# A change to a kernel

A Trainium2 kernel in Tile. Each change is traced through the code before it is run; then its result is given, and at the end why.

## The inputs

From the reference program:

~~~python
D_MODEL = 1024
BATCH = 1
SEQ = 512
DEPTH = 2
CHUNK = 64
N_MIXERS = 2
N_LAYERS_A = (DEPTH + N_MIXERS - 1) // N_MIXERS
N_LAYERS_B = DEPTH // N_MIXERS
CONV_A_WIDTH = 31
CONV_B_WIDTH = 3
N_GROUPS = 4
EXPERTS_PER_GROUP = 8
N_EXPERTS = N_GROUPS * EXPERTS_PER_GROUP
TOP_K = 2
D_EXPERT = D_MODEL // 2
ROUTE_BLOCK = 128
ALPHA = (2.0 * DEPTH) ** 0.25
BETA = (8.0 * DEPTH) ** -0.25
LN_EPS = 1e-5
kernel_name = "hybrid_conv_hmoe_deepnorm_adaln"
_drawn_inputs = setup_inputs
def setup_inputs(seed: int = 0) -> dict:
    key = jax.random.key(seed)
    ks = jax.random.split(key, 26)
    D, F = D_MODEL, D_EXPERT
    nrm = lambda k, shape, s: jax.random.normal(k, shape, jnp.float32) * s
    return {
        "x": nrm(ks[0], (BATCH, SEQ, D), 1.0),
        "c": nrm(ks[1], (BATCH, D), 1.0),
        "ada_w": nrm(ks[2], (DEPTH, D, 6 * D), 0.5 * D ** -0.5),
        "ada_b": nrm(ks[3], (DEPTH, 6 * D), 0.01),
        "a_w_in": nrm(ks[4], (N_LAYERS_A, D, 2 * D), D ** -0.5),
        "a_b_in": nrm(ks[5], (N_LAYERS_A, 2 * D), 0.01),
        "a_w_dw": nrm(ks[6], (N_LAYERS_A, CONV_A_WIDTH, D), CONV_A_WIDTH ** -0.5),
        "a_b_dw": nrm(ks[7], (N_LAYERS_A, D), 0.01),
        "a_ln_g": 1.0 + nrm(ks[8], (N_LAYERS_A, D), 0.01),
        "a_ln_b": nrm(ks[9], (N_LAYERS_A, D), 0.01),
        "a_w_out": nrm(ks[10], (N_LAYERS_A, D, D), BETA * D ** -0.5),
        "a_b_out": nrm(ks[11], (N_LAYERS_A, D), 0.01),
        "b_w_in": nrm(ks[12], (N_LAYERS_B, D, 3 * D), D ** -0.5),
        "b_w_dw": nrm(ks[13], (N_LAYERS_B, CONV_B_WIDTH, D), CONV_B_WIDTH ** -0.5),
        "b_w_out": nrm(ks[14], (N_LAYERS_B, D, D), BETA * D ** -0.5),
        "mix_ln_g": 1.0 + nrm(ks[15], (DEPTH, D), 0.01),
        "mix_ln_b": nrm(ks[16], (DEPTH, D), 0.01),
        "ffn_ln_g": 1.0 + nrm(ks[17], (DEPTH, D), 0.01),
        "ffn_ln_b": nrm(ks[18], (DEPTH, D), 0.01),
        "r_w_group": nrm(ks[19], (DEPTH, D, N_GROUPS), D ** -0.5),
        "r_b_group": nrm(ks[20], (DEPTH, N_GROUPS), 0.01),
        "r_w_expert": nrm(ks[21], (DEPTH, D, N_EXPERTS), D ** -0.5),
        "r_b_expert": nrm(ks[22], (DEPTH, N_EXPERTS), 0.01),
        "e_w_gate": nrm(ks[23], (DEPTH, N_EXPERTS, D, F), D ** -0.5),
        "e_w_up": nrm(ks[24], (DEPTH, N_EXPERTS, D, F), D ** -0.5),
        "e_w_down": nrm(ks[25], (DEPTH, N_EXPERTS, F, D), BETA * F ** -0.5),
    }
def setup_inputs(seed=0):
    import zlib
    import numpy as np
    out = dict(_drawn_inputs(seed))
    spreads = {}
    factors = {'a_b_in': 7.358,
     'a_b_dw': 4.652,
     'a_ln_g': 5.368,
     'a_ln_b': 7.573,
     'a_b_out': 3.825,
     'mix_ln_b': 2.744,
     'ffn_ln_g': 2.949,
     'ffn_ln_b': 8.099,
     'r_b_group': 4.645,
     'r_b_expert': 6.759}
    for name, (base, spread) in spreads.items():
        noise = np.random.default_rng([zlib.crc32(name.encode()), seed]).standard_normal(out[name].shape)
        drawn = base * np.exp(spread * noise) if base else spread * noise
        out[name] = __import__('jax').numpy.asarray(drawn.astype(out[name].dtype))
    for name, factor in factors.items():
        out[name] = (out[name] * factor).astype(out[name].dtype)
    return out
~~~

## The kernel

This version passes the check below. Parts that the changes do not touch are left out, as marked.

~~~python
from collections import deque
from contextlib import ExitStack
from itertools import zip_longest
import concourse.bass as bass
import concourse.tile as tile
from concourse import mybir
from concourse._compat import with_exitstack
F32 = mybir.dt.float32
F32R = mybir.dt.float32r
BF = mybir.dt.bfloat16
I32 = mybir.dt.int32
AF = mybir.ActivationFunctionType
OP = mybir.AluOpType
AX = mybir.AxisListType
ET = mybir.EngineType
D = 1024
SEQ = 512
KD = 8
NQ = 4
DEPTH = 2
NE = 32
NG = 4
CAP = 64
TAPS = 31
ALPHA = (2.0 * DEPTH) ** 0.25
EPS = 1e-5
RING = 6
NW2 = 21
LAST = 3
BIG = 1e30
FAR = 4096.0
PASSES = ((2, 2), (1, 1, 1, 1), (4,), (2, 2), (3, 1), (2, 2), (4,), (2, 2), (2, 2), (3, 1), (4,), (2, 2), (2, 2),
          (2, 2), (4,), (1, 1, 1, 1))
NP = len(PASSES)
SLOTS = [n for p in PASSES for n in p]
FIRST = [sum(len(p) for p in PASSES[:g]) for g in range(NP)]
RANKS = [-2, -1] + [0] * (NE - 2)
for _r, _p in enumerate(sorted(range(2, NE), key=lambda p: (-SLOTS[p], p))):
    RANKS[_p] = _r
STEPS = (0, 1, 1, 1, 1, 1, 1, 0)
TAPS_PE = (0, 0, 0, 0, 0, 0, 0, 10)
TAPS_G = (12, 12, 12, 12, 12, 11, 11, 6)
@with_exitstack
def trunk_kernel(ctx: ExitStack, tc: tile.TileContext, x, c, ada_w, ada_b, a_w_in, a_b_in, a_w_dw, a_b_dw,
# ... lines 45 to 48 left out
    sb = ctx.enter_context(tc.tile_pool(name="sb", bufs=1))
    pp = ctx.enter_context(tc.tile_pool(name="pp", bufs=1, space=bass.MemoryType.PSUM))
    ctx.enter_context(tc.manual_schedule())
    V, S, G, PE = nc.vector, nc.scalar, nc.gpsimd, nc.tensor
    def T(shape, dt, tag, bufs=1):
        return sb.tile(shape, dt, name=tag, tag=tag, bufs=bufs)
    def W(shape, dt=F32):
        return sb.tile(shape, dt, name="w2", tag="w2", bufs=NW2)
    def M(shape, dt=F32):
        return sb.tile(shape, dt, name="w4", tag="w4", bufs=4)
    PB = {"a": 4, "b": 2, "c": 2}
    def P(tag, shape=(128, 512)):
        return pp.tile(list(shape), F32, name="p" + tag, tag=tag, bufs=PB[tag])
    def bc(ap, shape):
        return ap.to_broadcast(shape)
    todo, have = deque(), deque()
    state = {"out": 0}
    ids = {}
    def pump(n=RING):
        while todo and state["out"] < n:
            have.append(todo.popleft()())
            state["out"] += 1
    def unit():
        return have.popleft()
    def done(n=1):
        state["out"] -= n
        pump()
    def R(shape):
        return sb.tile(shape, F32, name="ring", tag="ring", bufs=RING)
    def u_ada(i, r, kp):
        def f():
            t = R([128, 2, 2048])
            nc.sync.dma_start(t, ada_w[i, kp * 256:(kp + 1) * 256, r * 2048:(r + 1) * 2048]
                              .rearrange("(k p) n -> p k n", p=128))
            return t
        return f
    def u_ada1(i, v, kq):
        def f():
            t = R([128, 4, D])
            w = ada_w[i, kq * 512:(kq + 1) * 512, v * D:(v + 1) * D].rearrange("(k p) n -> p k n", p=128)
            for z in (slice(0, 3), slice(3, 4)) if kq else (slice(0, 4),):
                nc.sync.dma_start(t[:, z], w[:, z])
            return t
        return f
    def u_ain(q):
        def f():
            t = R([128, KD, 2, 256])
            for h in (1, 0):
                nc.sync.dma_start(t[:, :, h, :], a_w_in[0, :, h * D + q * 256:h * D + q * 256 + 256]
                                  .rearrange("(k p) n -> p k n", p=128))
            return t
        return f
    def u_bin(nb):
        def f():
            t = R([128, 3, KD, 128])
            for z, part in enumerate((1, 2, 0)):
                nc.sync.dma_start(t[:, z], b_w_in[0, :, part * D + nb * 128:part * D + nb * 128 + 128]
                                  .rearrange("(k p) n -> p k n", p=128))
            return t
        return f
    def u_out(w, h):
        def f():
            t = R([128, 4, D])
            nc.sync.dma_start(t, w[h * 512:(h + 1) * 512, :].rearrange("(k p) n -> p k n", p=128))
            return t
        return f
    def experts(i, g):
        if g == 0:
            return [slice(0, 1), slice(1, 2)]
        if (i, g) not in ids:
            ids[i, g] = [bass.ds(nc.values_load(ids[i][:1, p:p + 1], engines=[ET.SP], min_val=0, max_val=NE - 1), 1)
                         for p in range(FIRST[g], FIRST[g] + len(PASSES[g]))]
        return ids[i, g]
    def u_gu(i, g, u):
        def f():
            n = 4 // len(PASSES[g])
            t = R([128, 4 // n, n, 2, 512])
            for s, e in enumerate(experts(i, g)):
                for z, w in enumerate((e_w_gate, e_w_up)):
                    nc.sync.dma_start(t[:, s, :, z, :], w[i, e, u * n * 128:(u + 1) * n * 128, :]
                                      .rearrange("o (k p) n -> p (o k) n", p=128))
            return t
        return f
    def u_dn(i, g, u):
        def f():
            n = 4 // len(PASSES[g])
            t = R([128, 4 // n, n, D])
            for s, e in enumerate(experts(i, g)):
                nc.sync.dma_start(t[:, s], e_w_down[i, e, u * n * 128:(u + 1) * n * 128, :]
                                  .rearrange("o (k p) n -> p (o k) n", p=128))
            return t
        return f
    def q_ada(i, r):
        return [u_ada(i, r, kp) for kp in range(4)]
    todo += [u_ada1(0, 1, 0), u_ada1(0, 1, 1), u_ain(0), u_ada1(0, 0, 0), u_ada1(0, 0, 1)]
    rest = deque(q_ada(0, 1) + [u_ada1(0, v, kq) for v in (4, 5) for kq in range(2)])
    for nb, n in enumerate(STEPS):
        todo += [u_ain(nb // 2)] if nb and nb % 2 == 0 else []
        todo += [rest.popleft() for _ in range(n)]
    for i in range(DEPTH):
        if i == 1:
            todo += [u_bin(nb) for nb in range(2)]
            for nb in range(2, KD):
                todo += [u_bin(nb), u_ada1(1, 1 + nb // 2, nb % 2)]
        else:
            todo += list(rest)[:-1]
        todo += [u_out((a_w_out, b_w_out)[i][0], h) for h in range(2)]
        todo += [u_ada1(1, 5, 0), u_ada1(1, 5, 1)] if i else list(rest)[-1:] + q_ada(1, 0)
        for g in range(NP):
            n = len(PASSES[g])
            todo += [u_gu(i, g, u) for u in range(2 * n)] + [u_dn(i, g, u) for u in range(n)]
    rows = [W([128, 128]) for _ in range(5)]
    RC = {}
    def prow(E, t, r, ap):
        n = ap.shape[0]
        E.dma_start(rows[t][r:r + n, :], ap)
        return r + n
    r = prow(nc.sync, 0, 0, c.rearrange("o (r p) -> (o r) p", p=128))
    prow(nc.sync, 0, r, ada_b.rearrange("l (r p) -> (l r) p", p=128))
    X = T([128, NQ, D], F32, "X")
    nc.sync.dma_start(X, x[0].rearrange("(q p) d -> p q d", p=128))
    pump(1)
    r = 0
    for name, ap in (("b_in", a_b_in), ("b_dw", a_b_dw), ("ln_g", a_ln_g), ("ln_b", a_ln_b), ("b_out", a_b_out),
                     ("mg", mix_ln_g), ("mb", mix_ln_b), ("fg", ffn_ln_g), ("fb", ffn_ln_b)):
        RC[name] = r
        r = prow(nc.sync, 1, r, ap.rearrange("l (r p) -> (l r) p", p=128))
        if name == "b_out":
            pump(2)
    n1 = r
    prow(nc.sync, 2, 0, a_w_dw[0, :16].rearrange("k (r p) -> (k r) p", p=128))
    prow(nc.sync, 3, 0, a_w_dw[0, 16:].rearrange("k (r p) -> (k r) p", p=128))
    prow(nc.sync, 4, 0, b_w_dw[0].rearrange("k (r p) -> (k r) p", p=128))
    pump()
    def half(q, h):
        return X[:, q, h * 512:(h + 1) * 512]
    def load_router(i):
        t = W([128, KD, NG + NE])
        S.dma_start(t[:, :, :NG], r_w_group[i].rearrange("(k p) n -> p k n", p=128))
        S.dma_start(t[:, :, NG:], r_w_expert[i].rearrange("(k p) n -> p k n", p=128))
        return t
    def fold_router(i, rw, aff, off):
        p = P("c")
        for k in range(KD):
            PE.matmul(p[:, :NG + NE], bc(off[:, k:k + 1], [128, 128]), rw[:, k, :], start=k == 0, stop=k == KD - 1)
        V.tensor_add(rb[:, i, :], rb[:, i, :], p[:, :NG + NE])
        V.tensor_mul(rw, rw, bc(aff[:, :, None], [128, KD, NG + NE]))
    IOTA = dict(allow_small_or_imprecise_dtypes=True)
    jp = W([128, 128], I32)
    G.iota(jp, pattern=[[1, 128]], base=0, channel_multiplier=-1)
    ident = T([128, 128], F32, "ident")
    V.tensor_scalar(ident, jp, 0.0, None, op0=OP.is_equal)
    before = T([128, 128], BF, "before")
    V.tensor_scalar(before, jp, 0.0, None, op0=OP.is_gt)
    ones_b = T([128, 128], BF, "ones_b")
    V.memset(ones_b, 1.0)
    mw = W([128, 128])
    V.memset(mw, 1.0 / D)
    ones = T([128, 32], F32, "ones")
    V.memset(ones, 1.0)
    few = T([128, 6], F32, "few")
    epst, warm, shb = few[:, 0:1], few[:, 1:2], few[:, 2:6]
    V.memset(epst, EPS)
    U = T([128, KD * SEQ], F32, "RC")
    ut = [U[:, (nb % 4) * 544:(nb % 4) * 544 + TAPS - 1 + SEQ] for nb in range(KD)]
    for nb in range(4):
        G.memset(ut[nb][:, :TAPS - 1], 0.0)
    slot = T([128, 128], F32, "slot")
    G.iota(slot, pattern=[[1, 128]], base=0, channel_multiplier=0, **IOTA)
    rev = T([128, NE], F32, "rev")
    G.iota(rev, pattern=[[-1, NE]], base=NE, channel_multiplier=0, **IOTA)
    lim = T([1, 8], F32, "lim")
    G.iota(lim, pattern=[[CAP, 8]], base=0, channel_multiplier=0, **IOTA)
    ecol = T([NE, 4], F32, "ecol")
    G.iota(ecol[:, 0:1], pattern=[[0, 1]], base=0, channel_multiplier=1, **IOTA)
    V.tensor_scalar(ecol[:, 1:2], ecol[:, 0:1], -1.0, float(NE), op0=OP.mult, op1=OP.add)
    V.tensor_scalar(ecol[:, 2:3], ecol[:, 0:1], 2.0, None, op0=OP.is_ge)
    V.tensor_scalar(ecol[:, 3:4], ecol[:, 0:1], 2.0, 0.0, op0=OP.subtract, op1=OP.min)
    rank = T([NE, NE], BF, "rank")
    cap = T([1, NE], BF, "cap")
    for p in range(NE):
        G.memset(rank[:, p:p + 1], float(RANKS[p]))
        G.memset(cap[:, p:p + 1], 32.0 * SLOTS[p])
    side = {}
    for kind in set(PASSES):
        if len(kind) > 1:
            t = side[kind] = T([128, len(kind)], F32, "side%d" % (len(side),))
            V.memset(t, 0.0)
            o = 0
            for s, n in enumerate(kind):
                for _ in range(n):
                    V.memset(t[o:o + 32, s:s + 1], 1.0)
                    o += 32
    rb = T([128, DEPTH, NG + NE], F32, "rb")
    for i in range(DEPTH):
        G.dma_start(rb[:, i, :NG], bc(r_b_group[i:i + 1, :], [128, NG]))
        G.dma_start(rb[:, i, NG:], bc(r_b_expert[i:i + 1, :], [128, NE]))
    colA = T([128, 104], F32, "colA")
    colP = T([128, n1], F32, "colP")
    dwc = W([128, TAPS * 8])
    dwb = T([128, 24], F32, "dwb")
    def columns(t, n, dst):
        p = P("b")
        PE.transpose(p[:, :n], rows[t][:n, :], ident[:n, :n])
        V.tensor_copy(dst, p[:, :n])
    def pcol(name, j, n=1):
        return colP[:, RC[name] + j:RC[name] + j + n]
    columns(0, 104, colA)
    cact = T([128, KD], F32, "cact")
    S.activation(cact, colA[:, :KD], AF.Silu)
    cw = W([128, KD, 32])
    V.tensor_copy(cw, bc(cact[:, :, None], [128, KD, 32]))
    mods = [T([128, 48], F32, f"mods{i}") for i in range(DEPTH)]
    class Ada:
        def __init__(self, i, v, tag, n=2):
            self.i, self.v, self.n, self.tag, self.k, self.p = i, v, n, tag, 0, None
        def step(self, n=1):
            for _ in range(n):
                if self.p is None:
                    self.p = P(self.tag, (128, 256 * self.n))
                w = unit()
                c = 256 * self.n
                for kk in range(4 // self.n):
                    for j in range(4):
                        PE.matmul(self.p[32 * j:32 * j + 32, :], cw[:, self.k, :], w[:, kk, j * c:(j + 1) * c],
                                  start=self.k == 0, stop=self.k == KD - 1)
                    self.k += 1
                done()
            return self
        def copy(self):
            self.s = W([128, 256 * self.n])
            S.activation(self.s, self.p, AF.Copy)
            return self
        def finish(self):
            i, s, n = self.i, self.s, 2 * self.n
            q = P(self.tag, (128, 256 * self.n))
            for b in range(n):
                PE.transpose(q[:, b * 128:(b + 1) * 128], s[:, b * 128:(b + 1) * 128], ident)
            o = self.v * 8
            z = slice(o, o + 4 * n)
            V.tensor_add(mods[i][:, z].rearrange("p (j b) -> p b j", b=n),
                         q.rearrange("p (b j r) -> p b j r", b=n, r=32)[:, :, :, 0],
                         colA[:, 8 + i * 48:][:, z].rearrange("p (j b) -> p b j", b=n))
            for v in (1, 2, 4, 5):
                if self.v <= v < self.v + self.n:
                    V.tensor_scalar(mod(i, v), mod(i, v), 1.0, None, op0=OP.add)
    class AdaV(Ada):
        def __init__(self, i, v, tag, acc):
            super().__init__(i, v, tag, 1)
            self.acc = acc
        def step(self):
            w = unit()
            for kk in range(4):
                for h in range(2):
                    src, a = w[:, kk, h * 512:(h + 1) * 512], self.acc[h]
                    if self.k == 0:
                        V.tensor_scalar(a, src, cact[:, :1], None, op0=OP.mult)
                    else:
                        V.scalar_tensor_tensor(a, src, cact[:, self.k:self.k + 1], a, op0=OP.mult, op1=OP.add)
                self.k += 1
            done()
            return self
        def copy(self):
            self.p = P(self.tag, (128, 256))
            for j in range(4):
                PE.matmul(self.p[32 * j:32 * j + 32, :], ones, self.acc[j // 2][:, j % 2 * 256:j % 2 * 256 + 256],
                          start=True, stop=True)
            return super().copy()
    def mod(i, v):
        return mods[i][:, v * 8:v * 8 + 8]
    def affine(g, b, sc, sh):
        a = T([128, KD], F32, "affA", 2)
        o = T([128, KD], F32, "affB", 2)
        V.tensor_mul(a, g, sc)
        V.tensor_mul(o, b, sc)
        V.tensor_add(o, o, sh)
        return a, o
    def row(cols, scale=1.0, tag="b"):
        res = []
        for h in range(2):
            p = P(tag)
            for b in range(4):
                PE.transpose(p[:, b * 128:(b + 1) * 128], bc(cols[:, h * 4 + b:h * 4 + b + 1], [128, 128]), ident)
            res.append(W([128, 512]))
            S.activation(res[h], p, AF.Copy, scale=scale)
        return res
    def split(hi, lo, x, E=None):
        S.activation(hi, x, AF.Copy)
        (E or V).tensor_sub(lo, x, hi.bitcast(F32))
    def mm3(p, ah, al, bh, bl, start, stop):
        PE.matmul(p, ah, bh, start=start, stop=False)
        PE.matmul(p, ah, bl, start=False, stop=False)
        PE.matmul(p, al, bh, start=False, stop=stop)
    def spread(halves, then=None, between=None):
        st = T([128, 2, 6], F32, "bst", 2)
        for h in range(2):
            V.bn_stats(st[:, h, :], halves[h])
            if between and not h:
                between()
        mv = T([128, 4], F32, "mv", 2)
        V.bn_aggr(mv[:, 0:2], st)
        if then:
            then()
        S.activation(mv[:, 2:3], mv[:, 1:2], AF.Sqrt, bias=epst, scale=1.0)
        return mv
    def invert(mv):
        V.reciprocal(mv[:, 2:3], mv[:, 2:3])
        V.tensor_scalar(mv[:, 3:4], mv[:, 0:1], mv[:, 2:3], -1.0, op0=OP.mult, op1=OP.mult)
    def ln(q, then=None):
        mv = spread([half(q, 0), half(q, 1)], then)
        invert(mv)
        for h in range(2):
            if h:
                V.tensor_scalar(half(q, h), half(q, h), mv[:, 2:3], mv[:, 3:4], op0=OP.mult, op1=OP.add)
            else:
                S.activation(half(q, h), half(q, h), AF.Identity, bias=mv[:, 3:4], scale=mv[:, 2:3])
    def to_channels(q, a, o):
        res = []
        for h in range(2):
            p = P("c", (128, 4, 128))
            t = W([128, 4, 128])
            for b in range(4):
                k = h * 4 + b
                PE.transpose(p[:, b, :], X[:, q, k * 128:(k + 1) * 128], ident)
            for b in range(4):
                k = h * 4 + b
                if h == 0:
                    S.activation(t[:, b, :], p[:, b, :], AF.Identity, bias=o[:, k:k + 1], scale=a[:, k:k + 1])
                else:
                    V.tensor_scalar(t[:, b, :], p[:, b, :], a[:, k:k + 1], o[:, k:k + 1], op0=OP.mult, op1=OP.add)
            res.append(t)
        return res
    def scale_rows(q, a, o):
        for h in range(2):
            G.tensor_mul(half(q, h), half(q, h), a[h])
            G.tensor_add(half(q, h), half(q, h), o[h])
    class Out:
        def __init__(self, grow):
            self.w, self.grow, self.ws, self.u, self.ready = [unit(), unit()], grow, {}, {}, -1
        def fold(self, k):
            self.ws[k] = []
            for h in range(2):
                z = self.w[k // 4][:, k % 4, h * 512:(h + 1) * 512]
                G.tensor_mul(z, z, self.grow[h])
                hi = W([128, 512], F32R)
                S.activation(hi, z, AF.Copy)
                self.ws[k].append((hi, W([128, 512], F32R), z))
        def low(self, k):
            self.ready = k
            for hi, lo, z in self.ws[k]:
                V.tensor_sub(lo, z, hi.bitcast(F32))
            if k % 4 == 3:
                done()
        def early(self, k, u):
            t = W([128, 512], F32R), W([128, 512], F32R)
            split(*t, u)
            self.u[k] = t
        def run(self, uT, pre, uh, ul, extra, turn, copies, logits, choose, fill):
            def u(k):
                if k not in self.u:
                    pre(k)
                    S.activation(uh[:, k, :], uT[k // 2][:, k % 2, :], AF.Copy)
            def u_low(k):
                if k not in self.u:
                    V.tensor_sub(ul[:, k, :], uT[k // 2][:, k % 2, :], uh[:, k, :].bitcast(F32))
                    self.u[k] = uh[:, k, :], ul[:, k, :]
            def prod(k, q, halves=(0, 1)):
                qs = slice(q * 128, (q + 1) * 128)
                ukh, ukl = self.u[k]
                for h in halves:
                    mm3(acc[q, h], ukh[:, qs], ukl[:, qs], *self.ws[k][h][:2], start=k == 0, stop=k == KD - 1)
            last = range(KD - LAST, KD)
            u(0)
            u_low(0)
            if extra:
                rnd.copy().finish()
                self.low(0)
                self.fold(1)
            u(1)
            acc = {(q, h): P("bcaa"[q]) for q in range(NQ) for h in range(2)}
            for k in range(KD):
                if k + 2 < KD:
                    self.fold(k + 2)
                    u(k + 2)
                if k + 1 < KD:
                    u_low(k + 1)
                    if k + 1 > self.ready:
                        self.low(k + 1)
                if extra and k == KD - 3:
                    for q in range(NQ):
                        extra(q)
                if k < KD - LAST:
                    for q in range(NQ):
                        prod(k, q)
            for q in range(NQ):
                if q < 3:
                    for k in last:
                        prod(k, q)
                    if q == 2:
                        turn(0)
                else:
                    for h in range(2):
                        for k in last:
                            prod(k, q, (h,))
                        if h == 0:
                            turn(1)
                for h in range(2):
                    V.scalar_tensor_tensor(half(q, h), half(q, h), ALPHA, acc[q, h], op0=OP.mult, op1=OP.add)
                ln(q, (lambda: copies(q - 2)) if q >= 2 else None)
            turn(2)
            copies(2)
            logits(0)
            logits(1)
            if fill.n > 1:
                fill.step()
            turn(3)
            copies(3)
            logits(2)
            logits(3)
            choose()
            fill.step(2)
    xT = [M([128, 2, SEQ]) for _ in range(4)]
    for k in range(KD):
        p = P("a")
        for q in range(NQ):
            PE.transpose(p[:, q * 128:(q + 1) * 128], X[:, q, k * 128:(k + 1) * 128], ident)
        if k % 2:
            S.activation(xT[k // 2][:, k % 2, :], p, AF.Copy)
        else:
            V.tensor_copy(xT[k // 2][:, k % 2, :], p)
    Ada(0, 1, "b", 1).step(2).copy().finish()
    hT = T([128, KD, SEQ], F32, "RB")
    for k in range(KD):
        if k % 3 == 2:
            S.activation(hT[:, k, :], xT[k // 2][:, k % 2, :], AF.Copy, scale=mod(0, 1)[:, k:k + 1])
        else:
            V.tensor_scalar(hT[:, k, :], xT[k // 2][:, k % 2, :], mod(0, 1)[:, k:k + 1], None, op0=OP.mult)
    def columns_of_taps():
        for t, n, dst in ((1, n1, colP), (2, 128, dwc[:, :128]), (3, 120, dwc[:, 128:]), (4, 24, dwb)):
            columns(t, n, dst)
    class Shift:
        def spread(self):
            self.c = W([128, KD, 32])
            V.tensor_copy(self.c, bc(mod(0, 0)[:, :, None], [128, KD, 32]))
        def step(self, w):
            p = P("b", (128, 128))
            for k in range(KD):
                for j in range(4):
                    PE.matmul(p[32 * j:32 * j + 32, :], self.c[:, k, :], w[:, k, j // 2, j % 2 * 128:j % 2 * 128 + 128],
                              start=k == 0, stop=k == KD - 1)
            self.s = W([128, 128])
            S.activation(self.s, p, AF.Copy)
        def finish(self):
            q = P("b", (128, 128))
            PE.transpose(q, self.s, ident)
            V.tensor_add(shb.rearrange("p (h e) -> p h e", h=2), q.rearrange("p (h e r) -> p h e r", h=2, r=32)[:, :, :, 0],
                         pcol("b_in", 0, 16).rearrange("p (h e) -> p h e", h=2)[:, :, :2])
    uT = [M([128, 2, SEQ]) for _ in range(4)]
    vt = [uT[k // 2][:, k % 2, :] for k in range(KD)]
    def conv(nb):
        u = ut[nb]
        def src(j):
            return u[:, j:j + SEQ], dwc[:, j * 8 + nb:j * 8 + nb + 1]
        ne, ng = TAPS_PE[nb], TAPS_G[nb]
        vp = W([128, 512])
        for j in range(ng):
            a, wj = src(j)
            z = W([128, 512]) if j else vp
            S.activation(z, a, AF.Copy, scale=wj)
            if j:
                G.tensor_add(vp, vp, z)
        if ne:
            pe = P("a")
            for j in range(ne):
                PE.matmul(pe, diag[nb][j // 4][:, j % 4, :], src(ng + j)[0], start=j == 0, stop=j == ne - 1)
        acc = [P("b"), P("b")]
        for n, j in enumerate(range(ng + ne, TAPS)):
            a, wj = src(j)
            if n == 1 and nb >= 2:
                V.scalar_tensor_tensor(acc[n], a, wj, m0, op0=OP.mult, op1=OP.subtract)
            elif n < 2:
                V.tensor_scalar(acc[n], a, wj, 0.0 if n else pcol("b_dw", nb), op0=OP.mult, op1=OP.add)
            else:
                V.scalar_tensor_tensor(acc[n % 2], a, wj, acc[n % 2], op0=OP.mult, op1=OP.add)
        if nb == KD - 1:
            V.tensor_add(vp, vp, acc[1])
            V.tensor_add(vp, vp, pe)
            V.tensor_add(vt[nb], vp, acc[0])
        else:
            t = W([128, 512])
            V.tensor_copy(t, acc[1])
            V.tensor_add(t, t, acc[0])
            if ne:
                V.tensor_add(t, t, pe)
            G.tensor_add(vt[nb], vp, t)
    diag = {}
    def build_diag(nb):
        diag[nb] = [W([128, 4, 128]) for _ in range(0, TAPS_PE[nb], 4)]
        for j in range(TAPS_PE[nb]):
            t = TAPS_G[nb] + j
            S.activation(diag[nb][j // 4][:, j % 4, :], ident, AF.Copy, scale=dwc[:, t * 8 + nb:t * 8 + nb + 1])
    def moments(k):
        sq = W([128, 512])
        S.activation(sq, vt[k], AF.Square)
        for z, src in enumerate((vt[k], sq)):
            for q in range(NQ):
                PE.matmul(pm[32 * q:32 * q + 32, z, :], mw[:, 32 * q:32 * q + 32], src[:, q * 128:(q + 1) * 128],
                          start=k == 0 and z == 0, stop=k == KD - 1 and z == 1)
    def gate(nb):
        pg, pa = pga[nb]
        b = shb if nb < 2 else pcol("b_in", 0, 16)
        sg = W([128, 512])
        S.activation(sg, pg, AF.Sigmoid, bias=b[:, 2 + nb:3 + nb] if nb < 2 else b[:, 8 + nb:9 + nb], scale=1.0)
        V.scalar_tensor_tensor(ut[nb][:, TAPS - 1:], pa, b[:, nb:nb + 1], sg, op0=OP.add, op1=OP.mult)
# ... lines 563 to 566 left out
    for nb in range(KD):
# ... lines 568 to 571 left out
        for p, h in ((pg, 1), (pa, 0)):
# ... lines 573 to 584 left out
            if nb == 0:
                first.step()
                if not h:
                    first.copy()
                    columns_of_taps()
            if h and full:
# ... lines 591 to 597 left out
        if nb % 2 == 1:
            done()
        if nb == 2:
            p = P("c")
            PE.matmul(p, mw, vt[0], start=True, stop=True)
            m0 = W([128, 512])
            S.activation(m0, p, AF.Copy, scale=float(KD))
        if nb > 2:
            moments(nb - 3)
# ... lines 607 to 618 left out
        if rounds[0].k == KD:
            full = rounds.pop(0).copy()
        if nb == 5:
            grow = row(mod(0, 2), tag="a")
# ... lines 623 to 631 left out
    moments(KD - 2)
    rnd = rounds[0]
    moments(KD - 1)
    S.activation(warm, epst, AF.Sqrt)
# ... lines 636 to 642 left out
    V.scalar_tensor_tensor(mm[:, 3], mm[:, 1], -1.0, mm[:, 2], op0=OP.mult, op1=OP.mult)
    rnd.step()
    aff, off = affine(pcol("mg", 0, 8), pcol("mb", 0, 8), mod(0, 4), mod(0, 3))
    res = Out(grow)
    res.fold(0)
    rsb = [W([128, 512]) for _ in range(2)]
    for z in range(2):
# ... lines 650 to 654 left out
        else:
            S.activation(rsb[z], pr, AF.Copy)
    fold_router(0, rw, aff, off)
    rnd.step()
    def add_bias(q):
        for h in range(2):
            G.tensor_add(half(q, h), half(q, h), gb[h])
    def conv_norm(k):
        V.tensor_mul(vt[k], vt[k], rsb[0])
        V.tensor_add(vt[k], vt[k], rsb[1])
        S.activation(vt[k], vt[k], AF.Silu, bias=pcol("ln_b", k), scale=pcol("ln_g", k))
    pre = conv_norm
    for i in range(DEPTH):
        small = W([128, 512])
        def part(o, *shape):
            n = 1
            for d in shape:
                n *= d
            t = small[:, o:o + n]
            return t if len(shape) == 1 else t.rearrange("p (a b) -> p a b", a=shape[0])
# ... lines 675 to 677 left out
        O = T([128, NQ, NE], BF, "r_O")
# ... lines 679 to 682 left out
        def turn(q):
            hr[q] = [P("b", (128, 4, 128)) for _ in range(2)]
            for k in range(KD):
                PE.transpose(hr[q][k // 4][:, k % 4, :], X[:, q, k * 128:(k + 1) * 128], ident)
        def copies(q):
            for h in range(2):
                t = W([128, 4, 128])
                if h and q == NQ - 1:
                    V.tensor_copy(t, hr[q][h])
                else:
                    S.activation(t, hr[q][h], AF.Copy)
                hr[q][h] = t
        def logits(q):
            p = P("a")
            for k in range(KD):
                PE.matmul(p[:, :3 * (NG + NE)].rearrange("p (r n) -> p r n", r=3), hr[q][k // 4][:, k % 4, :],
                          bc(rw[:, k, None, :], [128, 3, NG + NE]), start=k == 0, stop=k == KD - 1)
            V.tensor_add(Lg[:, q, :], p[:, :NG], rb[:, i, :NG])
            V.tensor_add(Ew[:, q, :], p[:, NG:NG + NE], rb[:, i, NG:])
# ... lines 702 to 705 left out
        def first_max(dst, m, src, kk):
            sh = list(src.shape)
            V.tensor_reduce(m, src, axis=AX.X, op=OP.max)
            yield
            V.tensor_tensor(dst, src, bc(m[:, :, None], sh), op=OP.is_equal)
            yield
            V.tensor_mul(dst, dst, bc(rev[:, None, NE - sh[2]:], sh))
            yield
            V.tensor_reduce(kk, dst, axis=AX.X, op=OP.max)
            yield
            V.tensor_tensor(dst, dst, bc(kk[:, :, None], sh), op=OP.is_equal)
        def choose():
            for _ in zip_longest(first_max(e1, Fl(m1), El, Fl(kk)), first_max(go, gm, Lg, kg)):
                pass
            V.scalar_tensor_tensor(Ew, o1, -BIG, Ew, op0=OP.mult, op1=OP.add)
            for _ in first_max(e2, Fl(m2), El, Fl(kk)):
                pass
            V.tensor_add(O, o1, o2)
            V.tensor_mul(by_group(O), by_group(O), bc(go[:, :, :, None], [128, NQ, NG, NE // NG]))
        def by_group(t):
            return t.rearrange("p q (g e) -> p q g e", g=NG)
# ... lines 727 to 737 left out
        for q in range(NQ):
            for j in range(q):
                PE.matmul(pos[:, q, :NE], ones_b, O[:, j, :], start=j == 0, stop=False)
            PE.matmul(pos[:, q, :NE], before, O[:, q, :], start=q == 0, stop=True)
        flex.step(flex.n - 1).copy()
        VW = W([128, 2, NQ, NE])
        V.scalar_tensor_tensor(VW[:, 0], pos[:, :, :NE], FAR, O, op0=OP.add, op1=OP.mult)
        V.tensor_scalar(VW[:, 0], VW[:, 0], -FAR, None, op0=OP.add)
        def hits(dst, e):
            V.tensor_tensor(dst, bc(slot[:, None, :dst.shape[2]], dst.shape), bc(e[:, :, None], dst.shape),
                            op=OP.is_equal)
        def onehot(t, g, at):
            o = s = 0
            while s < len(PASSES[g]):
                n = PASSES[g].count(PASSES[g][s])
                c = 32 * PASSES[g][s]
                e = FIRST[g] + s
                sh = [128, t.shape[1], n, c]
                V.tensor_tensor(t[:, :, o:o + n * c].rearrange("p q (n c) -> p q n c", c=c),
                                bc(slot[:, None, None, :c], sh), bc(at[:, :, e:e + n, None], sh), op=OP.is_equal)
                s += n
                o += n * c
        def single(g, at, dt):
            t = W([128, NQ, 128], dt)
            onehot(t, g, at)
            return t, None
        def pair(Q, at):
            if Q == NP // 2:
                return single(NP - 1, at, F32R)
            t = [W([128, 2, 256], F32R) for _ in range(2)]
            for h in range(2):
                for j in range(2):
                    onehot(t[h][:, :, j * 128:j * 128 + 128], 2 * Q - 1 + j, at[:, 2 * h:2 * h + 2])
            return t
        def oh(Q, q, j=None):
            if ohs[Q][1] is None:
                return ohs[Q][0][:, q, :]
            r = ohs[Q][q // 2][:, q % 2, :]
            return r if j is None else r[:, j * 128:j * 128 + 128]
        def xe(Q, k, j=None):
            r = xes[Q][k // 4][:, k % 4, :]
            return r if j is None or Q % (NP // 2) == 0 else r[:, j * 128:j * 128 + 128]
# ... lines 780 to 804 left out
        V.scalar_tensor_tensor(kc[:, 1:2], cntc[:NE, :1], 2.0 * NE, ecol[:, 1:2], op0=OP.mult, op1=OP.add)
        S.activation(kc[:, 0:1], cntc[:NE, :1], AF.Copy)
        V.scalar_tensor_tensor(rk[:, 2, 2:], rk[:, 0, 2:], kc[:, 1:2], rk[:, 1, 2:], op0=OP.is_gt, op1=OP.mult,
                               accum_out=kc[:, 1:2])
# ... lines 809 to 811 left out
        def by_expert(z):
            p = P("a")
            for q in range(NQ):
                PE.transpose(p[:NE, q * 128:(q + 1) * 128], VW[:, z, q, :], ident)
            t = W([NE, 512])
            S.activation(t, p[:NE, :], AF.Copy)
            return t
        def by_place(t, tag):
            p = P("a", (128, NQ, 128))
            for q in range(NQ):
                PE.matmul(p[:, q, :NE], t[:, q * 128:(q + 1) * 128], perm, start=True, stop=True)
            d = T([128, NQ, NE], F32, tag)
            V.tensor_copy(d, p[:, :, :NE])
            return d
# ... lines 826 to 851 left out
        def counts():
            nbs = W([1, NE + 1])
            V.tensor_reduce(nbs[:, :NE], nbf[:, 1], axis=AX.X, op=OP.add)
            V.tensor_reduce(nbs[:, NE:], nbs[:, :NE], axis=AX.X, op=OP.max)
            V.tensor_copy(nbi, nbs)
        def cmat(ohq, C=None):
            p = P("c")
            for q in range(NQ):
                PE.transpose(p[:, q * 128:(q + 1) * 128], ohq(q), ident)
            if C is None:
                C = W([128, 512], F32R)
            S.activation(C, p, AF.Copy)
            return C
        def slot_weights(ohq, e, kind):
            n = len(kind)
            p = P("c")
            for q in range(NQ):
                PE.matmul(p[:, :n], ohq(q), Wd[:, q, e:e + n], start=q == 0, stop=q == NQ - 1)
            w = T([128, 5], F32, "ws", 4)
            if n == 1:
                V.tensor_copy(w[:, 4:5], p[:, :1])
            else:
                V.scalar_tensor_tensor(w[:, :n], p[:, :n], 1.0, side[kind], op0=OP.mult, op1=OP.mult,
                                       accum_out=w[:, 4:5])
            return w[:, 4:5]
        def add_out(q, d, p):
            V.tensor_add(half(q, d), half(q, d), p)
        def combine(pend, j):
            if pend is not None:
                C, ys = pend
                q, d = divmod(j, 2)
                p = P("b")
                for z in range(2):
                    PE.matmul(p, C[:, q * 128:(q + 1) * 128], ys[d][z], start=z == 0, stop=z == 1)
                add_out(q, d, p)
        def block(e, rest, eid, tiles):
# ... lines 888 to 893 left out
            for h, xt in enumerate((xa, xb)):
                p = P("c")
                for q in range(NQ):
                    for z, src in enumerate((nh, nl)):
                        PE.matmul(p.rearrange("p (k n) -> p k n", n=128), t[:, q, :],
                                  src[:, 4 * h:4 * h + 4, q * 128:(q + 1) * 128], start=q == 0 and z == 0,
                                  stop=q == NQ - 1 and z == 1)
                S.activation(xt, p, AF.Copy)
                p = P("c", (128, 4, 128))
                for b in range(4):
# ... lines 904 to 938 left out
        def blocks(j):
            return nc.values_load(nbi[:1, j:j + 1], min_val=0, max_val=SEQ // CAP)
# ... lines 941 to 955 left out
        def residual(q, tag):
            sums[q] = [P(tag), P(tag)]
            for d in range(2):
                PE.matmul(sums[q][d], ident, half(q, d), start=True, stop=False)
        pend = None
        for g, kind in enumerate(PASSES):
# ... lines 962 to 972 left out
            for k in range(KD):
# ... lines 974 to 979 left out
                if k % per == per - 1:
                    done()
                if g == 1:
                    if k == 0:
                        arow, brow = row(pcol("mg", i * 8, 8), ALPHA), row(pcol("mb", i * 8, 8), ALPHA)
                        for q in range(NQ):
                            scale_rows(q, arow, brow)
                    for item in {3: (0,), 4: (1, 2), 5: (3, 4), 6: (5, 6)}.get(k, ()):
                        combine(pend, item)
                elif k:
                    combine(pend, k - 1)
                if g == 0:
                    if k in (0, 2, 4):
                        gather(0, k + 2)
                    if k == 1:
                        flex.finish()
                    elif k == 5:
                        counts()
                        ohs.append(pair(1, Vd))
                if i == 0 and g == NP - 1 and k == 0:
                    nxt_aff = affine(pcol("fg", 0, 8), pcol("fb", 0, 8), mod(1, 1), mod(1, 0))
                if i == DEPTH - 1 and g == NP - 1 and k == 6:
                    arow, brow = row(pcol("fg", i * 8, 8)), row(pcol("fb", i * 8, 8))
                if k == 5 and g:
                    ws = slot_weights(ohq, FIRST[g], kind)
                    C = cmat(ohq)
            hid = W([128, 512])
            S.activation(hid, pgu[0], AF.Silu)
            if g == NP - 1:
                S.activation(warm, epst, AF.Sqrt)
            V.tensor_mul(hid, hid, pgu[1])
            combine(pend, 7)
            def ahead(n):
                if Q < NP // 2:
                    first = g == max(0, 2 * Q - 1)
                    if first and n == 0:
                        xes.append([M([128, 4, 256]) if Q + 1 < NP // 2 else W([128, 4, 128]) for _ in range(2)])
                    for k0 in (2 * n,) if Q == 0 else (4 * j + 2 * n,):
                        gather(Q + 1, k0)
            ahead(0)
            pt = P("b")
            for b in range(4):
                PE.transpose(pt[:, b * 128:(b + 1) * 128], hid[:, b * 128:(b + 1) * 128], ident)
            hT = W([128, 512])
            V.tensor_copy(hT, pt)
            ahead(1)
            pd = [P("a"), P("a")]
            for f in range(4):
                if f % per == 0:
                    w = unit()
                order = [(d, s) for d in range(2) for s in range(ns)]
                if g == NP - 1 and f == 3:
                    order.sort(key=lambda t: t[1])
                for d, s in order:
                    a, b = cols[s]
                    PE.matmul(pd[d][a:b, :], hT[:, f * 128 + a:f * 128 + b],
                              w[:, s, f % per, d * 512:(d + 1) * 512], start=f == 0, stop=f == 3)
                if f % per == per - 1:
                    done()
                    if g == 0:
                        if f < per:
                            GF = row(mod(i, 5))
                            t = by_expert(1)
                            ahead(2)
                            Wd = by_place(t, "Wd")
                            C = cmat(ohq)
                        else:
                            ws = slot_weights(ohq, FIRST[g], kind)
                            ahead(3)
                if g == NP - 1 and f < 2 + i:
                    residual(f, ("ba", "bca")[i][f])
            ys = [W([128, 512]) for _ in range(2)]
            for d in range(2):
                V.scalar_tensor_tensor(ys[d], pd[d], ws, GF[d], op0=OP.mult, op1=OP.mult)
            for d in range(2):
                y = W([128, 512], F32R), W([128, 512], F32R)
                split(*y, ys[d])
                ys[d] = y
            pend = (C, ys)
            if j == 1 and Q + 2 <= NP // 2:
                ohs.append(pair(Q + 2, Vd))
        if dbg is not None and stop == f"moe{i}":
            for j in range(8):
                combine(pend, j)
            nc.sync.dma_start(dbg.rearrange("(q p) d -> p q d", p=128), X)
            return
        C, ys = pend
        mvs = {}
        def total(q):
            for d in range(2):
                for z in range(2):
                    PE.matmul(sums[q][d], C[:, q * 128:(q + 1) * 128], ys[d][z], start=False, stop=z == 1)
        if i == DEPTH - 1:
            for n in range(NQ + 1):
                if n < NQ:
                    total(n)
                    if n == 2:
                        residual(3, "a")
                    mvs[n] = spread(sums[n])
                if n == 0:
                    continue
                q, mv = n - 1, mvs[n - 1]
                invert(mv)
                for h in range(2):
                    t = half(q, h)
                    if h == 0 or q == NQ - 1:
                        V.scalar_tensor_tensor(t, sums[q][h], mv[:, 0:1], arow[h], op0=OP.subtract, op1=OP.mult)
                        V.scalar_tensor_tensor(t, t, mv[:, 2:3], brow[h], op0=OP.mult, op1=OP.add)
                    else:
                        S.activation(t, sums[q][h], AF.Identity, bias=mv[:, 3:4], scale=mv[:, 2:3])
                        G.tensor_mul(t, t, arow[h])
                        G.tensor_add(t, t, brow[h])
                    nc.sync.dma_start(out[0, q * 128:(q + 1) * 128, h * 512:(h + 1) * 512], t)
            break
        aff, off = nxt_aff
        hh = T([128, KD, SEQ], F32R, "RB")
        hl = T([128, KD, SEQ], F32R, "RC")
        uT = [M([128, 2, SEQ]) for _ in range(4)]
        def channels(q):
            ch[q] = to_channels(q, aff, off)
        def parts_of(q):
            qs = slice(q * 128, (q + 1) * 128)
            for h, t in enumerate(ch[q]):
                split(hh[:, 4 * h:4 * h + 4, qs], hl[:, 4 * h:4 * h + 4, qs], t, G)
        def weights(w, parts, E=None):
            res = []
            for z, h in parts:
                s = W([128, 4, 128], F32R), W([128, 4, 128], F32R)
                split(*s, w[:, z, 4 * h:4 * h + 4, :], E)
                res.append(s)
            return res
        def products(z, qs):
            for k in range(KD):
                wh, wl = ws[2 * z + k // 4]
                mm3(pw[z][:, qs], wh[:, k % 4, :], wl[:, k % 4, :], hh[:, k, qs], hl[:, k, qs], start=k == 0,
                    stop=k == KD - 1)
        parts = [(z, h) for z in range(3) for h in range(2)]
        ch, pw, ws = {}, [], []
        w = unit()
        def normalize(q):
            mv = mvs[q]
            invert(mv)
            for h in range(2):
                S.activation(half(q, h), sums[q][h], AF.Identity, bias=mv[:, 3:4], scale=mv[:, 2:3])
        def plain(z, q):
            if z == len(pw):
                pw.append(P("a"))
            for k in range(KD):
                PE.matmul(pw[z][:, q * 128:(q + 1) * 128], w[:, z, k, :], ch[q][k // 4][:, k % 4, :], start=k == 0,
                          stop=k == KD - 1)
        total(0)
        mvs[0] = spread(sums[0])
        total(1)
        mvs[1] = spread(sums[1], None, lambda: normalize(0))
        residual(2, "a")
        total(2)
        normalize(1)
        channels(0)
        mvs[2] = spread(sums[2])
        residual(3, "b")
        total(3)
        plain(0, 0)
        channels(1)
        normalize(2)
        mvs[3] = spread(sums[3])
        parts_of(0)
        plain(1, 0)
        plain(0, 1)
        channels(2)
        normalize(3)
        parts_of(1)
        plain(2, 0)
        plain(1, 1)
        plain(2, 1)
        channels(3)
        plain(0, 2)
        plain(1, 2)
        plain(2, 2)
        parts_of(2)
        parts_of(3)
        plain(0, 3)
        plain(1, 3)
        plain(2, 3)
        done()
        for nb in range(KD):
            if nb:
                ws = nxt
                pw = [P("a") for _ in range(3)]
                for z in range(3):
                    products(z, slice(0, 512))
            if nb + 1 < KD:
                nxt = weights(unit(), parts)
                done()
            if nb > 1 and nb % 2:
                rnd.copy().finish()
            if 0 < nb < KD - 1:
                if nb % 2:
                    rnd = AdaV(1, 2 + nb // 2, "c", [W([128, 512]) for _ in range(2)])
                rnd.step()
            if nb == 1:
                arow, brow = row(pcol("fg", 0, 8), tag="b"), row(pcol("fb", 0, 8), tag="b")
                for q in range(NQ):
                    scale_rows(q, arow, brow)
            if nb == 3:
                grow = row(mod(1, 2), tag="c")
            if nb == KD - 2:
                rw = load_router(1)
            if nb == KD - 1:
                aff, off = affine(pcol("mg", 8, 8), pcol("mb", 8, 8), mod(1, 4), mod(1, 3))
                fold_router(1, rw, aff, off)
                res = Out(grow)
                for k in range(2):
                    res.fold(k)
                    res.low(k)
                    res.early(k, uT[0][:, k, :])
            sg = W([128, 512])
            S.activation(sg, pw[0], AF.Copy)
            u = W([128, SEQ])
            V.tensor_mul(u, sg, pw[1])
            t = W([128, 512])
            V.tensor_scalar(t, u, dwb[:, 16 + nb:17 + nb], None, op0=OP.mult)
            for j in (1, 2):
                V.scalar_tensor_tensor(t[:, j:], u[:, :SEQ - j], dwb[:, (2 - j) * 8 + nb:(2 - j) * 8 + nb + 1], t[:, j:],
                                       op0=OP.mult, op1=OP.add)
            V.tensor_mul(uT[nb // 2][:, nb % 2, :], t, pw[2])
        pre = lambda k: None
_INS = ['x', 'c', 'ada_w', 'ada_b', 'a_w_in', 'a_b_in', 'a_w_dw', 'a_b_dw', 'a_ln_g', 'a_ln_b', 'a_w_out', 'a_b_out',
        'b_w_in', 'b_w_dw', 'b_w_out', 'mix_ln_g', 'mix_ln_b', 'ffn_ln_g', 'ffn_ln_b', 'r_w_group', 'r_b_group',
        'r_w_expert', 'r_b_expert', 'e_w_gate', 'e_w_up', 'e_w_down']
_OUTS = [((1, 512, 1024), 'float32')]
def kernel(**inputs):
    import numpy as _np
    import concourse.bacc as _bacc
    import concourse.tile as _tile
    from concourse import mybir as _mybir
    from concourse.bass_utils import run_bass_kernel_spmd as _run
    nc = _bacc.Bacc("TRN2", target_bir_lowering=False, num_devices=1)
    arrays, args = {}, []
    for name in _INS:
        a = _np.ascontiguousarray(inputs[name])
        arrays[f"in_{name}_dram"] = a
        args.append(nc.dram_tensor(f"in_{name}_dram", a.shape, _mybir.dt.from_np(a.dtype), kind="ExternalInput").ap())
    for i, (shape, dtype) in enumerate(_OUTS):
        dt = _mybir.dt.from_np(_np.dtype(dtype))
        args.append(nc.dram_tensor(f"out_{i}_dram", shape, dt, kind="ExternalOutput").ap())
    with _tile.TileContext(nc) as tc:
        trunk_kernel(tc, *args)
    r = _run(nc, [arrays], core_ids=[0])
    got = tuple(r.results[0][f"out_{i}_dram"] for i in range(len(_OUTS)))
    return got[0]
~~~

## The check

Each version is built for the chip and then run in the instruction-level simulator with its race detector on. The run must end, and the outputs must be finite and agree with the reference within bounds. A version can fail by a data race, a semaphore race, a deadlock, NaN or inf, wrong values, a read of memory that it has not written, or a refusal by the build. The simulator fills memory that was never written with NaN and refuses most reads of bytes that still belong to an earlier tile. Tile gives a tile its slot at its first write; tiles of one tag take their slots in the order in which the code first writes them, while other ready work may be reordered; a deadlock over slots is found when the kernel is built.

## Change 1, to the kernel above

~~~diff
--- before.py
+++ after.py
@@ -293,9 +293,9 @@
                 if self.v <= v < self.v + self.n:
                     V.tensor_scalar(mod(i, v), mod(i, v), 1.0, None, op0=OP.add)
     class AdaV(Ada):
-        def __init__(self, i, v, tag, acc):
+        def __init__(self, i, v, tag, room):
             super().__init__(i, v, tag, 1)
-            self.acc = acc
+            self.acc, self.s = (room[:, 0], room[:, 1]), room[:, 2, :256]
         def step(self):
             w = unit()
             for kk in range(4):
@@ -313,7 +313,8 @@
             for j in range(4):
                 PE.matmul(self.p[32 * j:32 * j + 32, :], ones, self.acc[j // 2][:, j % 2 * 256:j % 2 * 256 + 256],
                           start=True, stop=True)
-            return super().copy()
+            S.activation(self.s, self.p, AF.Copy)
+            return self
     def mod(i, v):
         return mods[i][:, v * 8:v * 8 + 8]
     def affine(g, b, sc, sh):
@@ -1169,12 +1170,18 @@
                     products(z, slice(0, 512))
             if nb + 1 < KD:
                 nxt = weights(unit(), parts)
+                if nb == 0:
+                    state["out"] += 1
                 done()
+                if nb == 0:
+                    room = R([128, 8, 512])
             if nb > 1 and nb % 2:
                 rnd.copy().finish()
+                if nb == KD - 1:
+                    done()
             if 0 < nb < KD - 1:
                 if nb % 2:
-                    rnd = AdaV(1, 2 + nb // 2, "c", [W([128, 512]) for _ in range(2)])
+                    rnd = AdaV(1, 2 + nb // 2, "c", room[:, 3 * (nb // 2 % 2):])
                 rnd.step()
             if nb == 1:
                 arow, brow = row(pcol("fg", 0, 8), tag="b"), row(pcol("fb", 0, 8), tag="b")
~~~

### Trace

1. Hunks in order.
 - `AdaV.__init__`: takes `room`; `self.acc` becomes `room[:, 0]`, `room[:, 1]`; `self.s` becomes `room[:, 2, :256]`.
 - `AdaV.copy`: writes `self.s` directly instead of taking a `W` tile; PSUM tag "c" is unchanged.
 - Projection loop, `nb == 0`: `state["out"] += 1` before `done()`, then `room = R([128, 8, 512])` on tag "ring" (6 slots).
 - `nb == KD - 1`: an extra `done()` after the last `finish()`.
 - AdaV creation: the two `W` accumulators give way to `room[:, 3 * (nb // 2 % 2):]`.

2. Shape and size. `R([128, 8, 512])` holds 4096 fp32 per partition, 16 KiB. `u_ada` uses `[128, 2, 2048]`, also 4096. The slot size of tag "ring" does not grow, and tag "w2" keeps its 21 buffers, so no space sum changes.

3. Indices. AdaV is created at nb = 1, 3, 5. The base is 3 * (0 % 2) = 0, then 3 * (1 % 2) = 3, then 3 * (2 % 2) = 0. The rows used are 0, 1, 2, then 3, 4, 5, then 0, 1, 2 again; row 5 is below 8. Each acc is [128, 512]; `self.acc[j // 2][:, j % 2 * 256:...]` gives [128, 256] for j = 0..3, matching `self.p` of (128, 256). `finish` has n = 2 and reads `s[:, 0:128]` and `s[:, 128:256]`, inside the 256 columns.

4. Are all bytes written before being read? With k == 0, `V.tensor_scalar(a, src, cact[:, :1], None, op0=OP.mult)` overwrites both halves fully before `scalar_tensor_tensor` reads `a`. `S.activation(self.s, self.p, AF.Copy)` fills s before the transposes. `super().__init__(i, v, tag, 1)` assigns no `s`, and the new line comes after it anyway. Rows 6 and 7 and the tail of rows 2 and 5 are never written or read.

5. Ring count at nb = 0. The `done()` after `plain(2, 3)` leaves out = 6, since `todo` still holds many units. Then `weights(unit(), parts)` takes b_in unit 1 and leaves 5 in `have`. out becomes 7, and `done()` makes it 6; `while todo and state["out"] < n` is false, so nothing is pumped. Five loaded units plus the reserved room make six.

6. Trip nb = 1. `unit()` takes b_in unit 2, and `done()` gives out 5, pumps one and returns to 6. This DMA writes its ring tile before `room` is first written, because `room` gets its slot only at the AdaV step. Does this order block? The DMA can take the slot of b_in unit 1. `room` then takes a slot that is free once the splits in `weights` have read b_in unit 2. Those splits sit earlier on ScalarE and VectorE than room's first V write. They in turn need w2 slots released by earlier `products`, which need nothing from `room`. No cycle arises.

7. Still nb = 1: `step` pops the next unit. The list is b_in 2, ada (1,2,0), b_in 3, ada (1,2,1), so it pops ada (1,2,0). V writes room rows 0 and 1, and `done()` pumps a tile that reuses the ada slot once V has read it. Four units remain before this pump and five after. Together with room that is six live tiles.

8. Middle trip nb = 3. `weights` takes b_in 4. `rnd.copy().finish()` reads rows 0, 1 and writes and reads row 2. The new AdaV has v = 3 and rows 3, 4. Its unit is ada (1,3,0), in list order for `1 + nb // 2` with list nb = 4. V writes rows 3, 4 while PE transposes row 2 in `finish`; VectorE's add in `finish` reads the transposes' result and stands before those writes in VectorE's order, and the bytes are disjoint. At nb = 5 rows 0, 1 are rewritten. Their last readers are the `ones` matmuls of nb = 3, and Tile records that write-after-read on the same tile and adds the wait. Row 2 is next written by the copy at nb = 7, after the nb = 3 transposes, under the same tracking.

9. Would a slot held from nb = 1 to 7 stall later ring tiles if slots rotated strictly? Tag "w2" answers: `GF = row(mod(i, 5))` stays live over all sixteen passes while far more than 21 other w2 tiles are written. Slots are taken as they come free, so the five other ring slots keep cycling.

10. Last trips. At nb = 6 `weights` takes b_in 7 and the step takes ada (1,4,1), leaving five in `have`. At nb = 7 no weights are taken; `rnd.copy().finish()` uses room for the last time, and `done()` makes out 5 and pumps one. That DMA waits on the transposes of `self.s`, which precede it. `Out(grow)` then pops the two `u_out` units at the front of `have`.

11. Does the catch-up pump reach a unit with unknown ids? After it, `have` is out 0, out 1, ada (1,5,0), ada (1,5,1) and two gate/up units of g = 0. `experts` returns constant slices for g == 0, so no `values_load` of ids[1] is needed. Later trips have the same count as before the change.

12. Is `rnd` used again after room is freed? `if extra: rnd.copy().finish()` in `run` would do so. The call is left out. However, that branch also runs `self.fold(1)`, and in layer 1 `res.fold(k)` for k = 0, 1 has already scaled the weights by `grow`. Taking it would scale twice, so the passing kernel cannot take it for i = 1. For i = 0, `rnd` is a round from before this loop.

13. Operand legality. V reads SBUF `w` and `acc`, both starting at partition 0, so the differing-quadrant case described in the Trainium skill (VectorE: DVE Perf Modes) does not arise. The in-place update has the same form with the same fp32 type. ScalarE reads PSUM and writes SBUF; PE reads fp32 SBUF operands. GpSimd does not touch room. PSUM tag "c" is claimed at the same points by `copy` and `finish`.

14. Effect of the removed w2 tiles. Two accumulators and one `s` per round leave the tag. Fewer w2 tiles relax the slot pressure.

15. Weighing. Values are computed by the same operations in the same order. The riskiest new access is the DMA pumped at nb = 7 into a ring slot, possibly room's, together with the reservation itself. It is closed by the added `done()` standing after `finish()` and by `state["out"] += 1` cancelling exactly one pump. The remaining doubt is the order in which `room` and the nb = 1 DMA get their slots, where step 6 found no cycle. The forecast is that the version passes.

Verdict before the run: it passes the check (chance of passing: 90 in 100).

### Result

The version passed the check.

## Why change 1 passed

A near version deadlocked:

~~~text
DeadlockException: Deadlock detected!
Tile ring_11711 (needed by I-11712, InstTensorScalarPtr from kernel.py::305) is waiting for a slot of tag 'ring' (without tag= or offset=, a tile's tag is its name) of pool 'sb' (bufs=6); all of that tag's slots are held by ring_11263, ring_11277, ring_11289, ring_11569, ring_11597, ring_11707.
Tile pa_11775 (needed by I-11824, InstMatmult from kernel.py::340) is waiting for a slot of tag 'a' of pool 'pp' (bufs=4); all of that tag's slots are held by pa_11609, pa_11610, pa_11773, pa_11774.
If the tiles on a line above must be live at the same time, raise bufs= for their tag or give some of them another tag.
[cut]
~~~

From that version to this one:

~~~diff
--- before.py
+++ after.py
@@ -1171,5 +1171,9 @@
             if nb + 1 < KD:
                 nxt = weights(unit(), parts)
+                if nb == 0:
+                    state["out"] += 1
                 done()
+                if nb == 0:
+                    room = R([128, 8, 512])
             if nb > 1 and nb % 2:
                 rnd.copy().finish()
@@ -1177,7 +1181,4 @@
                     done()
             if 0 < nb < KD - 1:
-                if nb == 1:
-                    state["out"] += 1
-                    room = R([128, 8, 512])
                 if nb % 2:
                     rnd = AdaV(1, 2 + nb // 2, "c", room[:, 3 * (nb // 2 % 2):])
~~~

The easiest place to break is the first write to `room` at nb = 1, `V.tensor_scalar(a, src, cact[:, :1], None, op0=OP.mult)`, because it needs a ring slot before the step can release one.

After `plain(2, 3)` and its `done()`, six units are in `have`. At nb = 0, `weights(unit(), parts)` leaves five. `state["out"] += 1` makes the following `done()` pump nothing. At nb = 1 one unit is taken and one pumped, so `have` again holds five, and `room` is the sixth tile of six.

The near version let nb = 0 pump, so `have` held six. Its trip nb = 1 took one and pumped one, and only then raised the count. Six loaded tiles then stood before `room`. The first of them is released only by the `step` whose opening instruction writes `room`. The message shows this: `ring_11711` is needed by I-11712, an InstTensorScalarPtr, with six ring tiles holding every slot. The waiting `pa_11775` is likely a consequence: VectorE, stuck at I-11712, never reads the older projection tiles `pa_11609` and `pa_11610`.

The rule comes from the task text and the message: a tile takes its slot at its first write, and a tag has only `bufs` slots. The extra `done()` at nb = 7 returns the reservation after the last `finish()`.

On a chip. No chip run of this version is shown, and a pass in the simulator leaves that open.

The trace in hindsight. The forecast was right. Steps 5 to 7 decided it: five loaded units plus `room` make six, both at nb = 0 and at the first write at nb = 1. The result settles step 15's doubt about the slot order of `room` and the nb = 1 DMA. The true risk was the place of the reservation, which step 15 names beside the nb = 7 DMA: the near version also wrote the nb = 1 DMA's tile before `room`, and failed because one more loaded tile stood before it. Step 12 rested on the left-out call of `run` and argued from double scaling by `fold`; the pass agrees with it. That no left-out line builds an `AdaV` with the old argument was not examined; the build's success settles it.

To carry over. When a long-lived tile is placed in a prefetch ring, count the loaded tiles at its first write, and check that the pump was held back before that point rather than just after the last refill.
